# A change to a kernel

A Trainium2 kernel in raw Bass. Each change is traced through the code before it is run; then its result is given, and at the end why.

## The inputs

From the reference program:

~~~python
D_MODEL = 1024
BATCH = 1
SEQ = 256
DEPTH = 4
N_MIXERS = 3
EPS = 1e-6
SB_HEAD_DIM = 64
SB_HEADS = D_MODEL // SB_HEAD_DIM
Q_BLOCK = 128
CHUNK = 128
SG_WIDTH = D_MODEL
SG_GROUPS = 8
SG_HEAD_DIM = SG_WIDTH // SG_GROUPS
SSM_GROUP = 16
SSM_GROUPS = D_MODEL // SSM_GROUP
SSM_STATE = 64
DT_MIN = 1e-3
DT_MAX = 1e-1
D_FF = 2816
CONV_K = 3
N_A = (DEPTH + 2) // 3
N_B = (DEPTH + 1) // 3
N_C = DEPTH // 3
DEPTH_2 = 1
GRID_W = 64
CTX_LEN = 256
ROPE_THETA = 10000.0
V_HEAD_DIM = 128
QK_NOPE_DIM = 128
QK_ROPE_DIM = 64
Q_LORA_RANK = 256
KV_LORA_RANK = 256
MLA_HEADS = D_MODEL // (2 * V_HEAD_DIM)
MLA_WIDTH = MLA_HEADS * V_HEAD_DIM
QK_HEAD_DIM = QK_NOPE_DIM + QK_ROPE_DIM
HGRN_KEY_DIM = 128
HGRN_VAL_DIM = 128
HGRN_HEADS = D_MODEL // (2 * HGRN_VAL_DIM)
HGRN_WIDTH = HGRN_HEADS * HGRN_KEY_DIM
CHUNK_2 = 64
MIX_WIDTH = MLA_WIDTH + HGRN_HEADS * HGRN_VAL_DIM
IN_COLS = sum(IN_SIZES)
D_FF_2 = -(-8 * D_MODEL // (3 * 256)) * 256
_drawn_inputs = setup_inputs
def setup_inputs(seed=0):
    out = dict(first_inputs(seed))
    for name, value in second_inputs(seed + 1).items():
        if name != "x":
            out[name + "_2"] = value
    return out
def setup_inputs(seed=0):
    import zlib
    import numpy as np
    out = dict(_drawn_inputs(seed))
    spreads = {}
    factors = {'sg_norm_g': 2.915,
     'ssm_lam_re': 8.0,
     'ssm_log_dt': 2.725,
     'ssm_b_re': 3.581,
     'ssm_b_im': 3.573,
     'ssm_c_re': 3.613,
     'ssm_c_im': 3.474,
     'ffn_conv_b': 4.426,
     'ctx_2': 4.007,
     'g_norm_mix_2': 3.686,
     'g_norm_ffn_2': 3.736,
     'g_q_norm_2': 8.0,
     'w_uq_2': 2.977,
     'g_kv_norm_2': 8.0,
     'lb_fwd_2': 7.446,
     'lb_bwd_2': 8.0,
     'g_hgrn_norm_2': 8.0}
    for name, (base, spread) in spreads.items():
        noise = np.random.default_rng([zlib.crc32(name.encode()), seed]).standard_normal(out[name].shape)
        drawn = base * np.exp(spread * noise) if base else spread * noise
        out[name] = __import__('jax').numpy.asarray(drawn.astype(out[name].dtype))
    for name, factor in factors.items():
        out[name] = (out[name] * factor).astype(out[name].dtype)
    return out
~~~

## The kernel

This version passes the check below. Parts that the changes do not touch are left out, as marked.

~~~python
from contextlib import ExitStack
import numpy as np
import concourse.bass as bass
from concourse import mybir
F32 = mybir.dt.float32
R32 = mybir.dt.float32r
BF16 = mybir.dt.bfloat16
ALU = mybir.AluOpType
ACT = mybir.ActivationFunctionType
AX = mybir.AxisListType
P = 128
T = 256
# ... lines 13 to 41 left out
def quarters(d):
    first, second, whole = slice(0, CH // 2), slice(CH // 2, CH), slice(0, CH)
    return ((first, whole), (second, second)) if d == 0 else ((first, first), (second, whole))
# ... lines 45 to 56 left out
CI, CNU, CNO, CON, CMK, CTR, CRT, CTB, CRO = 0, 128, 256, 384, 512, 640, 768, 832, 896
# ... lines 58 to 60 left out
CH = 64
# ... lines 62 to 79 left out
        self.bank = 0
def program(nc, wst, mst, crow, vec, cst, xin, sgw, sgb, sbc, ctxin, ropes, out):
    with ExitStack() as ctx:
# ... lines 83 to 96 left out
        CST = sb("CST", [P, NCST])
# ... lines 98 to 102 left out
        SM = sb("SM", [P, 512])
        PS = ctx.enter_context(nc.psum_tensor("PS", [P, 8, 512], F32))
        def ar(off, *shape):
            n = int(np.prod(shape))
            v = AR[:, off:off + n]
            if len(shape) == 2:
                return v.rearrange("p (a b) -> p a b", b=shape[1])
            if len(shape) == 3:
                return v.rearrange("p (a b c) -> p a b c", b=shape[1], c=shape[2])
            return v
        ident, negU, negones, ones = (CST[:, o:o + P] for o in (CI, CNU, CNO, CON))
# ... lines 114 to 117 left out
        SCP = SM[:, 256:512].rearrange("p (k s) -> p k s", s=32)
# ... lines 119 to 128 left out
        RMS = SM[:, 0:T]
        RSTD = SM[:, T:2 * T]
# ... lines 131 to 136 left out
        RMSC, RCOL = SM[:, 248:250], SM[:, 250:252]
# ... lines 138 to 170 left out
        PH, NN, SIN1, COS1, PH2, ARE, AIM = (SM[:, 8 + 32 * i:40 + 32 * i] for i in range(7))
# ... lines 172 to 175 left out
        AR64, AI64, JRE, JIM, JA, JB, JC, JD = (SM[:, 32 * i:32 * i + 32] for i in range(8))
# ... lines 177 to 184 left out
        GL = [ar(10240 + 4096 * d, 2, 4, T) for d in range(2)]
        HV = ar(0, 4, 512)
# ... lines 187 to 191 left out
        RC = ar(MW + 1024, 512)
        RQ = ar(MW + 1536, T)
        PB = ar(4096, 2, 512)
        PT = ar(5120, 512)
        RP = ar(MW + 2048, 2, T)
        RT = [AR[0:64, MW + 2560:MW + 3584], AR[0:64, 4096:5120]]
        CB = [ar(o, 4, T) for o in (16384, 2048)]
        CA1 = [ar(o, 4, T) for o in (17408, 8192)]
# ... lines 200 to 206 stand in the diff
        KD = [GL[d][:, 0] for d in range(2)]
# ... lines 208 to 213 stand in the diff
                 "conv1", "silu_ready", "hid_ready", "hh_ready", "hl_ready", "x_in2", "gain_in", "square", "square_sum", "col_sum", "rmsc_ready",
                 "rcol_ready", "diag_ready", "row_sum", "rstd_row", "conv2", "gu_ready", "y_out", "acc_taken", "acc_ready", "setup",
                 "zc_ready", "ex_ready", "ln_ready", "sp_ready", "wb_ready", "sc_ready", "c_ready", "o_ready",
                 "gss_ready", "grms_ready", "grstd_ready", "gvn_ready", "mix_ready", "gs_ready", "gtril",
                 "gy_ready", "glu_sig", "glu_mul", "link", "s5_step", "s5_dt", "s5_den", "s5_bt", "s5_set", "s5_c2", "s5_k0",
# ... lines 219 to 230 stand in the diff
        @block.sync
        def _(sp):
            sp.dma_start(VEC[:, 0:GAINS], vec[:, 0:GAINS]).then_inc(S["gain_in"], 16)
            sp.dma_start(XT[:, 0:4, :], xin[:, 0:4, :]).then_inc(S["x_in"], 16)
            sp.dma_start(raw[:, 0, :], wst[0]).then_inc(w_loaded[0], 16)
            sp.dma_start(XT[:, 4:8, :], xin[:, 4:8, :]).then_inc(S["x_in2"], 16)
            sp.dma_start(CST[:, :], cst).then_inc(S["const_in"], 16)
            sp.dma_start(VEC[:, GAINS:], vec[:, GAINS:]).then_inc(S["vec_in"], 16)
# ... lines 239 to 261 left out
            def late(n):
# ... lines 263 to 268 left out
                elif n > 9 or n < 8:
                    sp.wait_ge(S["ml_used"], n - 1)
# ... lines 271 to 291 left out
        def _(act):
            t = Tally()
            def split_hi(s, it=None):
# ... lines 295 to 299 left out
                act.activation(whi[:, r, :], raw[:, u % RING, :], ACT.Copy).then_inc(S["w_hi"], 1)
# ... lines 301 to 324 left out
            def norm(shift=None, at=0):
                rms()
                for k in range(KT):
                    act.wait_ge(S["xn_ready"], t.xn + 1)
                    t.xn += 1
                    if shift is None:
                        act.activation(XH[:, k, at:at + T], XN[:, k, :], ACT.Copy).then_inc(S["op_hi"], 1)
# ... lines 332 to 345 left out
            def scales():
# ... lines 347 to 351 left out
                if t.free == 8:
                    act.wait_ge(S["ml_used"], 9)
                    act.activation(CRMS, CSS, ACT.Sqrt, bias=vcol("eps", 0), scale=1.0 / D).then_inc(S["ctx_rms"], 1)
            def norm_twice():
# ... lines 356 to 358 left out
                act.wait_ge(S["second"], 1)
                act.activation(R2, R2, ACT.Sqrt, bias=vcol("eps", 0), scale=1.0 / D).then_inc(S["second_rms"], 1)
# ... lines 361 to 379 left out
            def ffn(layer, conv=True, aside=None, tail=None, then=None):
# ... lines 381 to 398 left out
                def hidden(h, it=None):
# ... lines 400 to 403 left out
                    act.activation(HH[:, :, :], HID, ACT.Copy).then_inc(S["hh_ready"], 1)
# ... lines 405 to 445 left out
            def silu_row(n):
                act.wait_ge(S["c_in"], 16 * n)
                act.activation(CROW, CROW, ACT.Silu).then_inc(S["c_row"], 1)
# ... lines 449 to 532 left out
            def turned(ph):
# ... lines 534 to 536 left out
                for ri in range(2):
                    act.activation(BX[ph][ri], PS[:, 2 * ri:2 * ri + 2, :].rearrange("p a (k n) -> p (a k) n", n=P),
                                   ACT.Copy).then_inc(S["s5_b"], 1)
            def state_space(i):
# ... lines 541 to 549 left out
                act.activation(K0T, PS[:, 7, 0:256].rearrange("p (k n) -> p k n", n=32), ACT.Copy)\
# ... lines 551 to 553 left out
                for b in range(4):
# ... lines 555 to 558 left out
                    act.activation(XH[:, 2 * b:2 * b + 2, T:2 * T], y, ACT.Copy).then_inc(S["op_hi"], 1)
# ... lines 560 to 573 left out
            def last_mixer():
                def wide(n):
                    return 4 + 2 * (n % 2)
                def taken(dst, src, **kw):
                    act.activation(dst, src, ACT.Copy, **kw).then_inc(S["wide_taken"], 1)
# ... lines 579 to 598 left out
                def gates(d, i):
                    step()
                    b = wide(t.wide)
                    for s in range(2):
                        a = act.activation(GK[d][:, s, 2 * i:2 * i + 2, :], PS[:, b:b + 2, s * T:(s + 1) * T], ACT.Copy)
# ... lines 604 to 619 left out
                def decays(d, part):
                    b, mid = CB[d], GL[d][:, 1]
                    if part == 0:
                        act.wait_ge(S["d1_ready"], d + 1)
                        act.activation(KA[d], mid, ACT.Exp, scale=-1.0).then_inc(S["e1_ready"], 1)
                        last = 0 if d else CH - 1
                        act.activation(EL[d], b.rearrange("p h (c t) -> p h c t", c=4)[:, :, :, last], ACT.Exp)\
# ... lines 627 to 657 left out
                act.activation(QN, PS[:, 0:2, :].rearrange("p a (b c) -> p (a b) c", b=2), ACT.Copy, scale=scale)\
                    .then_inc(S["q_out"], 1)
                act.activation(QR[0:64], PS[0:64, 2:4, :].rearrange("p a (b c) -> p (a b) c", b=2), ACT.Copy,
# ... lines 661 to 691 left out
                for i in range(2):
# ... lines 693 to 695 left out
                    taken(HV[:, :, 256 * i:256 * i + 256], PS[:, b:b + 2, :].rearrange("p a (c f) -> p (a c) f", c=2))
                    if i == 0:
                        act.wait_ge(S["wide_taken"], t.wide - 1)
                        act.activation(HG, HG, ACT.Silu).then_inc(S["hg_ready"], 1)
                        split_hi(t.s)
                        t.s += 1
                act.wait_ge(S["mla_om"], 8)
                for k in range(4):
                    a = act.activation(XH[:, k, 0:T], QN[:, k, :], ACT.Copy)
# ... lines 705 to 710 stand in the diff
                for b in range(2):
                    act.wait_ge(S["h_sum"], b + 1)
                    act.activation(W3[:, 512 * b:512 * b + 512], PS[:, 2 + b, :], ACT.Sqrt, bias=vcol("eps", 0),
                                   scale=1.0 / P).then_inc(S["h_rms"], 1)
                for b in range(2):
                    act.wait_ge(S["h_y"], 3 + b)
                    act.activation(XH[:, 4 + 2 * b:6 + 2 * b, 0:T],
                                   W1[:, 512 * b:512 * b + 512].rearrange("p (h t) -> p h t", h=2), ACT.Copy)\
# ... lines 719 to 730 left out
            act.dma_start(CROW, crow).then_inc(S["c_in"], 16)
# ... lines 732 to 742 left out
            act.dma_start(CROW, crow).then_inc(S["c_in"], 16)
# ... lines 744 to 754 left out
        def _(dve):
# ... lines 756 to 797 left out
            def scales():
# ... lines 799 to 802 left out
                for c in range(2):
                    ins = dve.tensor_scalar(DG[:, c * P:(c + 1) * P], ident, RCOL[:, c:c + 1], None, ALU.mult)
                ins.then_inc(S["diag_ready"], 1)
                if t.free == 7:
                    dve.wait_ge(S["ctx_rms"], 1)
                    dve.reciprocal(CINV, CRMS).then_inc(S["ctx_inv"], 1)
# ... lines 809 to 812 left out
                if t.free == 8:
                    dve.wait_ge(S["ctx_inv"], 1)
                    for c in range(2):
                        ins = dve.tensor_scalar(DG[:, c * P:(c + 1) * P], ident, CINV[:, c:c + 1], None, ALU.mult)
                    ins.then_inc(S["ctx_diag"], 1)
            def scaled(dst, scale=1.0):
                used(t.u)
                dve.scalar_tensor_tensor(dst, PS[:, 4 + t.pp % 2, :].rearrange("p (a b) -> p a b", a=2), scale,
                                         RSTD.unsqueeze(1).broadcast_to([P, 2, T]), ALU.mult, ALU.mult)\
# ... lines 822 to 824 left out
            def gains_twice():
# ... lines 826 to 828 left out
                dve.tensor_tensor(GG[:, :, 1], fg, fg, ALU.mult).then_inc(S["gains2"], 1)
            def norm_twice():
# ... lines 831 to 833 left out
                dve.tensor_tensor(R2, PS[:, 6, 2:4], R11, ALU.mult).then_inc(S["second"], 1)
                dve.wait_ge(S["second_rms"], 1)
# ... lines 836 to 838 left out
                for dg, scale in ((DG, I12), (DG1, I1)):
                    for c in range(2):
                        ins = dve.tensor_scalar(dg[:, c * P:(c + 1) * P], ident, scale[:, c:c + 1], None, ALU.mult)
                    ins.then_inc(S["row_diag"], 1)
                dve.wait_ge(S["row_twice"], 1)
# ... lines 844 to 853 left out
                dve.wait_ge(S["row_twice"], 2)
# ... lines 855 to 867 left out
            def modulated(n, bank):
                dve.wait_ge(S["mod_sum"], n + 1)
                dve.tensor_tensor(MODV[:, 16 * n:16 * n + 16, :].rearrange("p (q c) r -> p q c r", c=4),
                                  PS[:, bank, 0:32].rearrange("p (c q r) -> p q c r", q=4, r=2),
                                  VEC[:, VC["b_mod"] + 16 * n:VC["b_mod"] + 16 * n + 16]
                                  .rearrange("p (q c) -> p q c", c=4).unsqueeze(3).broadcast_to([P, 4, 4, 2]),
                                  ALU.add).then_inc(S["mod_vec"], 1)
            def modulated_gain(i):
# ... lines 876 to 878 left out
                g = VEC[:, VC[name]:VC[name] + KT].unsqueeze(2).broadcast_to([P, KT, r])
                dve.scalar_tensor_tensor(MODG[:, i, :, 0:r], sc, 1.0, g, ALU.add, ALU.mult).then_inc(S["mod_gain"], 1)
            def late_rows(n):
                if n in (0, 9):
                    dve.wait_ge(S["c_row"], n // 9 + 1)
# ... lines 884 to 888 left out
                ins.then_inc(S["ml_used"], 1)
            def late_sums():
                dve.wait_ge(S["ml_used"], 17)
# ... lines 892 to 895 left out
            def context_squares(n):
# ... lines 897 to 900 left out
                ins.then_inc(S["ml_used"], 1)
            def context_operand(p):
                if p == 0:
                    dve.wait_ge(S["ctx_in"], 32)
                    dve.wait_ge(S["ctx_row"], 1)
# ... lines 906 to 1085 left out
            def gating(i):
# ... lines 1087 to 1096 left out
                for c in range(2):
                    dve.tensor_tensor_reduce(GJ[:, c, :], GV[:, c, :], GV[:, c, :], 1.0, 0.0, ALU.mult, ALU.add,
                                             SM[:, c:c + 1]).then_inc(S["gss_ready"], 1)
                dve.wait_ge(S["grms_ready"], 1)
                dve.reciprocal(SM[:, 4:6], SM[:, 2:4]).then_inc(S["grstd_ready"], 1)
# ... lines 1102 to 1140 left out
            def link(ins):
                links[0] += 1
                ins.then_inc(S["link"], 1)
                dve.wait_ge(S["link"], links[0])
            def state_space(i):
# ... lines 1146 to 1162 left out
                def products(s):
# ... lines 1164 to 1168 left out
                    tok = slice(64 * (s % 2), 64 * (s % 2) + 64)
# ... lines 1170 to 1178 left out
                def scans(s):
# ... lines 1180 to 1201 left out
                    if s == 7:
                        dve.wait_ge(S["rot_ready"], 8)
                        dve.tensor_tensor(wk[1], wk[1], ts, ALU.mult)
                        dve.tensor_tensor(wk[3], wk[3], tc, ALU.mult).then_inc(S["x5_last"], 1)
# ... lines 1206 to 1250 left out
            def last_mixer():
# ... lines 1252 to 1320 left out
                def differences(d):
                    b = CB[d].rearrange("p h (c t) -> p (h c) t", t=CH)
                    mid, end = (CH // 2, 0) if d else (CH // 2 - 1, CH - 1)
                    for tt, at in ((GL[d][:, 1], mid), (GL[d][:, 0], end)):
                        ins = dve.tensor_tensor(tt.rearrange("p h (c t) -> p (h c) t", t=CH), b,
                                                b[:, :, at:at + 1].broadcast_to([P, 16, CH]), ALU.subtract)
# ... lines 1327 to 1329 left out
                def queries(d):
                    dve.wait_ge(S["e1_ready"], 4 * d + 4)
                    dve.wait_ge(S["wide_taken"], 13)
                    link(dve.tensor_tensor(QA[d], QA[d], HQ, ALU.mult))
                    link(dve.tensor_tensor(EQ[d], EQ[d], HQ, ALU.mult))
                def keys(d):
                    dve.wait_ge(S["e2_ready"], d + 1)
                    link(dve.tensor_tensor(KA[d], KA[d], GK[d][:, 0], ALU.mult))
                    dve.tensor_tensor(KD[d], KD[d], GK[d][:, 0], ALU.mult).then_inc(S["qk_ready"], 1)
                    dve.wait_ge(S["qk_ready"], d + 1)
                link(dve.memset(M64, 1.0))
                link(dve.memset(M64.rearrange("p (a b) -> p a b", b=CH)[:, :, 0:1], 0.0))
# ... lines 1342 to 1354 left out
                keys(0)
                cos, sin = RP[0:64, 0, :], RP[0:64, 1, :]
                def b4(v):
                    return v.unsqueeze(1).broadcast_to([64, 4, T])
                ahead(t.u)
                t.u += 1
                for i, (x, rot, cc, ss) in enumerate((
# ... lines 1362 to 1365 left out
                    link(dve.tensor_tensor(ta, x, cc, ALU.mult))
# ... lines 1367 to 1369 left out
                for i in range(10):
# ... lines 1371 to 1388 left out
                    if i == 6:
                        queries(0)
                queries(1)
                keys(1)
                kwt = W1, W2
                for d in range(2):
                    dve.wait_ge(S["kwt"], d + 1)
                    dve.tensor_copy(kwt[d], PS[:, 2 * d:2 * d + 2, :].rearrange("p a b -> p (a b)"))\
                        .then_inc(S["kwt_out"], 1)
# ... lines 1398 to 1440 stand in the diff
                ins.then_inc(S["op_lo"], 1)
                dve.wait_ge(S["hg_ready"], 1)
                hg = HG.rearrange("p h t -> p (h t)")
                for b in range(2):
                    dve.wait_ge(S["h_sq"], b + 1)
                    dve.scalar_tensor_tensor(W1[:, 512 * b:512 * b + 512], PS[:, b, :], vcol("g_on", 0),
                                             hg[:, 512 * b:512 * b + 512], ALU.mult, ALU.mult)\
                        .then_inc(S["h_y"], 1)
                for b in range(2):
                    c = slice(512 * b, 512 * b + 512)
                    dve.wait_ge(S["h_rms"], b + 1)
                    link(dve.reciprocal(W3[:, c], W3[:, c]))
                    dve.wait_ge(S["h_y"], 2)
                    dve.tensor_tensor(W1[:, c], W1[:, c], W3[:, c], ALU.mult).then_inc(S["h_y"], 1)
                for b in range(2):
                    dve.wait_ge(S["h_y"], 3 + b)
# ... lines 1457 to 1472 left out
            dve.tensor_copy(IDB[:, :], ident).then_inc(S["setup"], 1)
# ... lines 1474 to 1503 left out
        def _(pe):
            t = Tally()
            def product(dst, stat, mov, first, last, **kw):
                (sh, sl), (mh, ml) = stat, mov
                pe.matmul(dst, sh, mh, start=first, stop=False, **kw)
                pe.matmul(dst, sh, ml, start=False, stop=False, **kw)
                return pe.matmul(dst, sl, mh, start=False, stop=last, **kw)
# ... lines 1511 to 1522 left out
            def modulation_turned(n, bank):
                pe.wait_ge(S["mod_rows"], n + 1)
                rows = ident.rearrange("p (q r) -> p q r", r=32)[:, :, 0:2]
                for c in range(4):
                    mm = pe.matmul(PS[:, bank, 8 * c:8 * c + 8], MROW[:, c * P:(c + 1) * P], rows,
# ... lines 1528 to 1562 left out
            def scale_sums(unit, m, k):
# ... lines 1564 to 1577 left out
                if (unit, m, k, t.free) == (1, 1, 5, 8):
                    pe.wait_ge(S["ctx_diag"], 1)
                    for c in range(2):
                        mm = pe.matmul(PS[:, 6, c * P:(c + 1) * P], ones, DG[:, c * P:(c + 1) * P], start=True, stop=True)
                    mm.then_inc(S["ctx_row"], 1)
# ... lines 1583 to 1589 left out
            def sums_twice():
                kw = dict(skip_group_check=True)
                pe.wait_ge(S["gains2"], 1)
                pe.matmul(PS[:, 6, :], ZB[:, 0:P], ZB[:, :], start=True, stop=False, **kw)
                for mp in range(4):
                    pe.wait_ge(S["sq_ready"], 4 * t.norm + mp + 1)
                    for k in (2 * mp, 2 * mp + 1):
                        for c in range(2):
                            mm = pe.matmul(PS[:, 6, c:4:2], SQ[:, k, c * P:(c + 1) * P], GG[:, k, :],
                                           start=False, stop=(k == KT - 1), **kw)
                mm.then_inc(S["norm_sum"], 1)
                t.norm += 1
                for n, (dg, row) in enumerate(((DG, PS[:, 6, T:2 * T]), (DG1, PS[:, 7, 0:T]))):
                    pe.wait_ge(S["row_diag"], n + 1)
                    for c in range(2):
                        mm = pe.matmul(row[:, c * P:(c + 1) * P], ones, dg[:, c * P:(c + 1) * P], start=True, stop=True, **kw)
                    mm.then_inc(S["row_twice"], 1)
# ... lines 1607 to 1683 left out
            def attention():
# ... lines 1685 to 1691 left out
                kw = dict(skip_group_check=True)
                for p in range(10):
                    if p < 8:
# ... lines 1695 to 1701 left out
                        for first, last, queries in ((0, P, slice(0, T)), (P, T, slice(P, T))):
                            for i in range(2):
                                rows = slice(64 * i, 64 * i + 64)
# ... lines 1705 to 1708 left out
                    if 1 <= p < 9:
                        r = (p - 1) % 3
                        pe.wait_ge(S["sp_ready"], n0 + p)
                        for i in range(2):
                            b = PS[:, 2 * r + i, :]
                            s = SP[:, (p - 1) % 2, 384 * i:384 * i + 384]
                            pe.matmul(b[:, 0:T], negU, s[:, 0:T], start=False, stop=True, **kw)
                            pe.matmul(b[:, P:T], negones, s[:, T:T + P], start=False, stop=True, **kw)
                            mm = pe.matmul(b[:, T:T + P], negU, s[:, T:T + P], start=False, stop=True, **kw)
                        mm.then_inc(S["c_ready"], 1)
                    if p >= 2:
# ... lines 1720 to 1723 left out
                        for c in range(2):
                            for i in range(2):
                                f = (2 * h + i) * 64
                                wt = WB[:, h % 2, 384 * i + c * T:384 * i + T + c * P]
                                mm = pe.matmul(PS[64 * i:64 * i + 64, 6 + p % 2, c * P:T], V[:, c, f:f + 64], wt,
                                               start=(c == 0), stop=(c == 1), **kw)
# ... lines 1730 to 1750 left out
            def last_mixer():
# ... lines 1752 to 1758 left out
                def unit(kind, first=False):
                    b = pair()
                    slot = unit_ready(t.u)
                    if kind == "tokens":
                        for blk in range(4):
                            for k in range(KT):
                                mm = product(PS[:, b + blk // 2, (blk % 2) * 256:(blk % 2) * 256 + 256],
                                             x(k, blk * P, (blk + 1) * P), w(slot, k * 256, (k + 1) * 256),
# ... lines 1767 to 1798 left out
                for h in range(QHEADS):
                    for part, rows in ((0, P), (1, 64)):
                        for k in range(2):
                            c = 512 + 768 * k + (P * h if part == 0 else 512 + 64 * h)
                            mm = pe.matmul(PS[0:rows, 2 * part + h // 2, (h % 2) * T:(h % 2 + 1) * T],
                                           rw[:, c:c + rows], CQ[:, k, :], start=(k == 0), stop=(k == 1))
# ... lines 1805 to 1808 left out
                for i in range(4):
                    b = pair()
                    for j in range(2):
                        for k in range(2):
# ... lines 1813 to 1815 left out
                            else:
                                blk = 2 * (i - 2) + j
                                lhs, rhs = CKV[:, k, P * blk:P * blk + P], rw[:, D * k + 512:D * k + D]
# ... lines 1819 to 1828 left out
                def item(i):
                    if i < 8:
                        h, q = i // 2, slice((i % 2) * P, (i % 2 + 1) * P)
# ... lines 1832 to 1839 left out
                    if 1 <= i < 9:
# ... lines 1841 to 1844 left out
                        for k in range(4):
                            mm = pe.transpose(PS[:, 2, k * P:(k + 1) * P], PB[:, j % 2, k * P:(k + 1) * P], ident)
# ... lines 1847 to 1872 left out
                for d in range(2):
                    pe.wait_ge(S["kw_ready"], d + 1)
                    for blk in range(2):
                        for h in range(4):
                            mm = pe.transpose(PS[:, 2 * d + blk, h * P:(h + 1) * P],
                                              GK[d][:, 1, h, blk * P:(blk + 1) * P], ident)
                    mm.then_inc(S["kwt"], 1)
                unit("tokens")
                def start_states():
                    kwt = W1, W2
                    pe.wait_ge(S["wide_taken"], t.wide)
                    for d in range(2):
                        for h in range(4):
                            for blk in range(2):
                                mm = pe.matmul(PS[:, 6 + d, h * P:(h + 1) * P],
                                               kwt[d][:, blk * 512 + h * P:blk * 512 + (h + 1) * P],
                                               HV[:, 2 + blk, h * P:(h + 1) * P], start=(blk == 0), stop=(blk == 1))
                        mm.then_inc(S["s0_sum"], 1)
                pe.wait_ge(S["kwt_out"], 2)
# ... lines 1892 to 1944 stand in the diff
                        .then_inc(S["h_sum"], 1)
                pe.wait_ge(S["op_lo"], t.op + 1)
                for part in range(2):
                    for n in range(2):
                        b = 4 + (t.pp + n) % 2
                        slot = unit_ready(t.u + n)
                        if part == 0:
                            pe.matmul(PS[:, b, :], ZB[:, 0:P], ZB[:, :], start=True, stop=False, **kw)
                        for k in range(4 * part, 4 * part + 4):
                            if part and n == 0 and k % 2 == 0:
                                pe.wait_ge(S["op_lo"], t.op + k // 2)
                            for m in range(2):
                                mm = product(PS[:, b, m * T:(m + 1) * T], w(slot, k * 256 + m * P, k * 256 + m * P + P),
                                             x(k), False, k == KT - 1, **kw)
# ... lines 1959 to 1969 left out
            def turn(ph):
# ... lines 1971 to 1976 left out
                for ri, xb in enumerate(XB[ph]):
                    for k in range(KT):
                        mm = pe.matmul(PS[:, 2 * ri + k // 4, (k % 4) * P:(k % 4 + 1) * P],
                                       xb[:, 4 * k:4 * k + 4, :].rearrange("p q n -> p (q n)"), ident,
# ... lines 1981 to 1989 left out
            def state_space():
# ... lines 1991 to 2001 left out
                def inputs(b):
                    if b:
                        pe.wait_ge(S["bu_mult"], 2 * b)
                    for kk in range(2):
                        k = 2 * b + kk
                        for ri in range(2):
                            o = 256 * ri + 128 * kk
                            for ph in range(2):
                                for q in range(4):
                                    rows = slice(32 * q, 32 * q + 32)
                                    mm = pe.matmul(PS[:, q, o:o + 128], BX[1 - ph][ri][rows, k, :], U5[rows, k, ph:T:2],
                                                   start=(ph == 0), stop=(ph == 1), skip_group_check=True)
                    mm.then_inc(S["bu_ready"], 1)
                def outputs(s):
# ... lines 2016 to 2018 left out
                    kw = dict(skip_group_check=True)
                    if c == 0:
                        if b >= 2:
                            pe.wait_ge(S["y5_sum"], b - 1)
                        pe.matmul(bank, ZB[:, 0:P], ZB[:, :], start=True, stop=False, **kw)
                        for kk in range(2):
                            for q in range(4):
                                r = slice(32 * q, 32 * q + 32)
                                pe.matmul(bank[r, kk * T:kk * T + P], K0T[r, 2 * b + kk, :], U5[r, 2 * b + kk, 0:T:2],
                                          start=False, stop=False, **kw)
# ... lines 2029 to 2031 left out
                    else:
                        pe.wait_ge(S["x5_last"], 1)
                    n = 64 - c
                    for kk in range(2):
                        for i, (cm, cn, x5) in enumerate(((CRE, C2RE, 0), (CRE, C2RE, 2), (CIM, C2IM, 1), (CIM, C2IM, 3))):
                            for own in (True, False):
                                for q in range(4):
# ... lines 2039 to 2041 left out
                                    mm = pe.matmul(bank[32 * q:32 * q + 32, o:o + w], (cm if own else cn)[:, 8 * b + pos, :],
                                                   wk[x5][:, 64 * pos:64 * pos + w], start=False, stop=(i == 3), **kw)
# ... lines 2044 to 2078 left out
        def _(pool):
            links = [0]
            def link(ins):
                links[0] += 1
                ins.then_inc(S["s5_step"], 1)
                pool.wait_ge(S["s5_step"], links[0])
            def discretize():
                pool.wait_ge(S["col_sum"], 4)
                def b64(v):
                    return v.unsqueeze(2).broadcast_to([P, 32, 64])
                def b16(v):
                    return v.unsqueeze(2).broadcast_to([P, 32, 16])
# ... lines 2091 to 2109 left out
                for g in range(2):
                    r = slice(64 * g, 64 * g + 64)
                    h = slice(16 * g, 16 * g + 16)
# ... lines 2113 to 2202 left out
    both = np.stack([w_a.reshape(D, FT, P), w_g.reshape(D, FT, P)], axis=2).reshape(D, FT * 2 * P)
# ... lines 2204 to 2210 left out
def kernel(**inputs):
# ... lines 2212 to 2230 left out
    rows = lambda w: w.reshape(-1, P, w.shape[1]).transpose(1, 0, 2).reshape(P, -1)
# ... lines 2232 to 2290 left out
~~~

## The check

Each version is built for the chip and then run in the instruction-level simulator with its race detector on. The run must end, and the outputs must be finite and agree with the reference within bounds. A version can fail by a data race, a semaphore race, a deadlock, NaN or inf, wrong values, a read of memory that it has not written, or a refusal by the build. The simulator fills memory that was never written with NaN and refuses most reads of bytes that still belong to an earlier tile.

## Change 1, to the kernel above

~~~diff
--- before.py
+++ after.py
@@ -200,7 +200,7 @@
         W1, W2, W3 = AR[:, 3072:4096], AR[:, 4096:5120], AR[:, 18432:19456]
         M64 = VEC[:, VC["conv"]:VC["conv"] + 512]
         ST = ar(7168, 2, 4, P)
-        ATS = ar(12288, 2, 2, 256)
+        ATS = [ar(o, 2, 4, P) for o in (9216, 12288)]
         KDS = ar(13312, 2, 512)
         EQ, KA, RS = CB, CA1, CA1
         QA = [GL[d][:, 1] for d in range(2)]
@@ -208,6 +208,7 @@
         MX, NMX, PSM, PRS = (SM[:, 8 * i:8 * i + 8] for i in range(4))
         LBD = SM[:, 32:48].rearrange("p (d h r) -> p d h r", d=2, h=4)
         LBM, LBS, LBV, OML = (SM[:, 48 + 8 * i:56 + 8 * i].rearrange("p (d h) -> p d h", d=2) for i in range(4))
+        ELB = [SM[:, 112 + 4 * d:116 + 4 * d] for d in range(2)]
         EL = [SM[:, 80 + 16 * d:96 + 16 * d].rearrange("p (h c) -> p h c", c=4) for d in range(2)]
         names = ["const_in", "vec_in", "x_in", "sg_in", "s5_in", "w_hi", "w_lo", "w_used", "pp_taken",
                  "sq_ready", "norm_sum", "rms_ready", "rstd_ready", "xn_ready", "op_hi", "op_lo", "conv0",
@@ -219,12 +220,12 @@
                  "s5_angle", "s5_table", "s5_xb", "s5_turned", "s5_b", "bu_ready", "bu_mult",
                  "v_ready", "scan_ready", "rot_ready", "x5_ready", "jump", "jump_parts", "y5_ready", "y5_sum",
                  "gelu5", "silu_c", "scp_nil", "mod_rows", "mod_sum", "mod_vec", "ctx_in", "mod_gain",
-                 "c_in", "c_row", "x5_last", "ctx_rms", "ctx_inv", "ctx_diag", "ctx_row", "gains2", "second", "second_rms", "row_diag", "row_twice", "ml_in0", "ml_in1", "ml_used",
+                 "c_in", "c_row", "ats_nil", "x5_last", "ctx_rms", "ctx_inv", "ctx_diag", "ctx_row", "gains2", "second", "second_rms", "row_diag", "row_twice", "ml_in0", "ml_in1", "ml_used",
                  "normed", "wide_taken", "csq", "csum", "crms", "crinv", "cnormed", "kv_part", "q_out", "rot",
                  "roped", "mla_s", "mla_mx", "mla_p", "mla_pn", "mla_t", "mla_pt", "mla_o", "mla_om", "lb_d",
                  "lb_e", "hg_ready", "sig_ready", "f_ready", "lf_ready", "scan_r", "exp_r", "kw_ready",
                  "d1_ready", "e1_ready", "e2_ready", "qk_ready", "kwt", "kwt_out", "s0_sum", "s_ready",
-                 "at_sum", "kd_sum", "at_out", "kd_out", "su_sum", "h_out", "h_sq", "h_sum", "h_rms", "h_y"]
+                 "at_sum", "kd_sum", "at_out", "kd_out", "su_sum", "s_next", "cross_out", "eq_ready", "kd_ready", "h_out", "h_sq", "h_sum", "h_rms", "h_y"]
         S = {n: sem(n) for n in names}
         w_loaded = [sem(f"w_loaded{i}") for i in range(RING)]
         block = ctx.enter_context(nc.Block())
@@ -705,6 +706,21 @@
                 a.then_inc(S["op_hi"], 1)
                 t.u = OUT0
                 ahead(t.u)
+                def crossed(d):
+                    keys, queries = (slice(64 * e, 64 * e + 64) for e in (d, 1 - d))
+                    act.wait_ge(S["at_sum"], d + 1)
+                    act.activation(ATS[d][keys, :, :, queries],
+                                   PS[keys, 2 + 2 * d:4 + 2 * d, :].rearrange("p b (h q) -> p b h q", h=4)[:, :, :, queries],
+                                   ACT.Copy).then_inc(S["cross_out"], 1)
+                act.wait_ge(S["ats_nil"], 1)
+                crossed(0)
+                for d in range(2):
+                    act.wait_ge(S["s0_sum"], d + 1)
+                    act.activation(ST[:, d].rearrange("p h v -> p (h v)"), PS[:, 6 + d, :], ACT.Copy).then_inc(S["s_ready"], 1)
+                crossed(1)
+                for d in range(2):
+                    act.wait_ge(S["kd_sum"], d + 1)
+                    act.activation(KDS[:, d, :], PS[:, 6 + d, :], ACT.Copy).then_inc(S["kd_out"], 1)
                 act.wait_ge(S["h_out"], 1)
                 for b in range(2):
                     act.activation(W2[:, 512 * b:512 * b + 512], PS[:, b, :], ACT.Square).then_inc(S["h_sq"], 1)
@@ -1398,43 +1414,41 @@
                 t.u = OUT0
                 split_lo(t.s)
                 t.s += 1
-                link(dve.memset(ATS, 0.0))
-                n = 0
-                for i in range(4):
-                    for d in range(2):
-                        c = 3 - i if d else i
-                        r = slice(64 * (c % 2), 64 * (c % 2) + 64)
+                for d in range(2):
+                    ins = dve.memset(ATS[d], 0.0)
+                ins.then_inc(S["ats_nil"], 1)
+                dve.wait_ge(S["ats_nil"], 1)
+                def through(d):
+                    dve.wait_ge(S["at_sum"], d + 1)
+                    el = EL[d].rearrange("p h (b e) -> p h b e", e=2)
+                    eq = EQ[d].rearrange("p h (b e t) -> p h b e t", e=2, t=CH)[:, :, :, 1 - d, :]
+                    dve.tensor_tensor(eq, eq, el[:, :, :, d:d + 1].broadcast_to([P, 4, 2, CH]), ALU.mult)\
+                        .then_inc(S["eq_ready"], 1)
+                    k = KD[d][:, :, P * d + CH * d:P * d + CH * d + CH]
+                    dve.tensor_tensor(k, k, el[:, :, d, 1 - d:2 - d].broadcast_to([P, 4, CH]), ALU.mult).then_inc(S["kd_ready"], 1)
+                    link(dve.tensor_tensor(ELB[d], el[:, :, d, 0], el[:, :, d, 1], ALU.mult))
+                def masked(d):
+                    a4 = PS[:, 2 + 2 * d:4 + 2 * d, :].rearrange("p b (h q) -> p b h q", h=4)
+                    for e in range(2):
+                        r = slice(64 * e, 64 * e + 64)
                         mask = CST[r, CTB:CTB + CH] if d else tril[r, r]
-                        dve.wait_ge(S["at_sum"], n + d + 1)
-                        a4 = lambda v: v.rearrange("p (h t) -> p h t", h=4)
                         for rows, cols in quarters(d):
                             rr = slice(r.start + rows.start, r.start + rows.stop)
-                            w = cols.stop - cols.start
-                            ins = dve.tensor_tensor(a4(ATS[rr, d, c % 2, :])[:, :, cols], a4(PS[rr, 2 + d, 0:256])[:, :, cols],
-                                                    mask[rows, cols].unsqueeze(1).broadcast_to([CH // 2, 4, w]),
-                                                    ALU.mult)
-                        ins.then_inc(S["at_out"], 1)
-                    if i == 0:
-                        for d in range(2):
-                            dve.wait_ge(S["s0_sum"], d + 1)
-                            dve.tensor_copy(ST[:, d].rearrange("p h v -> p (h v)"), PS[:, 6 + d, :])\
-                                .then_inc(S["s_ready"], 1)
-                    for d in range(2):
-                        c = 3 - i if d else i
-                        r = slice(64 * (c % 2), 64 * (c % 2) + 64)
-                        n += 1
-                        if i < 3:
-                            dve.wait_ge(S["kd_sum"], n)
-                            dve.tensor_copy(KDS[r, d, :], PS[r, 4 + d, :]).then_inc(S["kd_out"], 1)
-                    for d in range(2):
-                        c = 3 - i if d else i
-                        if i < 3:
-                            dve.wait_ge(S["su_sum"], 2 * i + d + 1)
-                            for h in range(4):
-                                ins = dve.scalar_tensor_tensor(
-                                    ST[:, d, h, :], ST[:, d, h, :], EL[d][:, h, c:c + 1],
-                                    PS[:, 6 + d, h * P:(h + 1) * P], ALU.mult, ALU.add)
-                            ins.then_inc(S["s_ready"], 1)
+                            cc = slice(r.start + cols.start, r.start + cols.stop)
+                            ins = dve.tensor_tensor(
+                                ATS[d][rr, :, :, cc], a4[rr, :, :, cc],
+                                mask[rows, cols].unsqueeze(1).unsqueeze(1).broadcast_to([CH // 2, 2, 4, cols.stop - cols.start]),
+                                ALU.mult)
+                    ins.then_inc(S["at_out"], 1)
+                for d in range(2):
+                    through(d)
+                    masked(d)
+                for d in range(2):
+                    dve.wait_ge(S["su_sum"], d + 1)
+                    for h in range(4):
+                        ins = dve.scalar_tensor_tensor(ST[:, d, h, :], ST[:, d, h, :], ELB[d][:, h:h + 1],
+                                                       PS[:, 2 + 2 * d, h * P:(h + 1) * P], ALU.mult, ALU.add)
+                    ins.then_inc(S["s_next"], 1)
                 dve.wait_ge(S["op_hi"], t.op + 1)
                 for k in range(4):
                     ins = dve.tensor_tensor(XL[:, k, 0:T], QN[:, k, :], XH[:, k, 0:T].bitcast(F32), ALU.subtract)
@@ -1892,53 +1906,62 @@
                 kw = dict(skip_group_check=True)
                 for b in range(2):
                     pe.matmul(PS[:, b, :], ZB[:, 0:P], ZB[:, :], start=True, stop=False, **kw)
-                for i in range(4):
-                    for d in range(2):
-                        c = 3 - i if d else i
-                        r = slice(64 * (c % 2), 64 * (c % 2) + 64)
-                        tok = slice(CH * c, CH * c + CH)
-                        if i == 0:
-                            pe.wait_ge(S["qk_ready"], 2)
+                def scores(d):
+                    pe.wait_ge(S["qk_ready"], d + 1)
+                    for c in range(4):
+                        e = 64 * (c % 2)
                         for h in range(4):
                             for rows, cols in quarters(d):
-                                key = slice(tok.start + rows.start, tok.start + rows.stop)
-                                query = slice(tok.start + cols.start, tok.start + cols.stop)
                                 mm = pe.matmul(
-                                    PS[r.start + rows.start:r.start + rows.stop, 2 + d,
-                                       h * CH + cols.start:h * CH + cols.stop],
-                                    KA[d][:, h, key], QA[d][:, h, query], start=True, stop=True)
-                        mm.then_inc(S["at_sum"], 1)
-                    if i == 0:
-                        start_states()
-                    for d in range(2):
-                        c = 3 - i if d else i
-                        r = slice(64 * (c % 2), 64 * (c % 2) + 64)
-                        tok = slice(CH * c, CH * c + CH)
-                        if i < 3:
-                            for h in range(4):
-                                mm = pe.matmul(PS[r, 4 + d, h * P:(h + 1) * P], KD[d][:, h, tok], ident,
-                                               start=True, stop=True)
-                            mm.then_inc(S["kd_sum"], 1)
-                    for d in range(2):
-                        c = 3 - i if d else i
-                        r = slice(64 * (c % 2), 64 * (c % 2) + 64)
-                        tok = slice(CH * c, CH * c + CH)
-                        n = 2 * i + d + 1
-                        pe.wait_ge(S["at_out"], n)
-                        pe.wait_ge(S["s_ready"], n)
+                                    PS[e + rows.start:e + rows.stop, 2 + 2 * d + c // 2,
+                                       h * P + e + cols.start:h * P + e + cols.stop],
+                                    KA[d][:, h, CH * c + rows.start:CH * c + rows.stop],
+                                    QA[d][:, h, CH * c + cols.start:CH * c + cols.stop], start=True, stop=True)
+                    for blk in range(2):
+                        a, z = (CH * (2 * blk + e) for e in (d, 1 - d))
                         for h in range(4):
-                            o = PS[:, h // 2, (h % 2) * T + CH * c:(h % 2) * T + CH * c + CH]
-                            pe.matmul(o, ST[:, d, h, :], EQ[d][:, h, tok], start=False, stop=False, **kw)
-                            mm = pe.matmul(o, HV[:, c // 2, h * P:(h + 1) * P], ATS[:, d, c % 2, h * CH:(h + 1) * CH],
-                                           start=False, stop=(i == 3), **kw)
-                        if i == 3 and d == 1:
-                            mm.then_inc(S["h_out"], 1)
-                        if i < 3:
-                            pe.wait_ge(S["kd_out"], n)
-                            for h in range(4):
-                                mm = pe.matmul(PS[:, 6 + d, h * P:(h + 1) * P], KDS[r, d, h * P:(h + 1) * P],
-                                               HV[r, c // 2, h * P:(h + 1) * P], start=True, stop=True)
-                            mm.then_inc(S["su_sum"], 1)
+                            mm = pe.matmul(PS[CH * d:CH * d + CH, 2 + 2 * d + blk, h * P + CH * (1 - d):h * P + CH * (2 - d)],
+                                           KD[d][:, h, a:a + CH], EQ[d][:, h, z:z + CH], start=True, stop=True)
+                    mm.then_inc(S["at_sum"], 1)
+                def out(h, blk):
+                    return PS[:, h // 2, (h % 2) * T + P * blk:(h % 2) * T + P * blk + P]
+                def from_state(d, blk, last=False):
+                    for h in range(4):
+                        mm = pe.matmul(out(h, blk), ST[:, d, h, :], EQ[d][:, h, P * blk:P * blk + P], start=False, stop=last, **kw)
+                    return mm
+                def within(d):
+                    pe.wait_ge(S["at_out"], d + 1)
+                    pe.wait_ge(S["cross_out"], d + 1)
+                    for blk in range(2):
+                        for h in range(4):
+                            pe.matmul(out(h, blk), HV[:, blk, h * P:(h + 1) * P], ATS[d][:, blk, h, :], start=False, stop=False, **kw)
+                scores(0)
+                start_states()
+                scores(1)
+                for d in range(2):
+                    pe.wait_ge(S["s_ready"], d + 1)
+                    pe.wait_ge(S["eq_ready"], d + 1)
+                    from_state(d, d)
+                pe.wait_ge(S["s_ready"], 2)
+                for d in range(2):
+                    pe.wait_ge(S["kd_ready"], d + 1)
+                    for h in range(4):
+                        mm = pe.matmul(PS[:, 6 + d, h * P:(h + 1) * P], KD[d][:, h, P * d:P * d + P], ident, start=True, stop=True)
+                    mm.then_inc(S["kd_sum"], 1)
+                within(0)
+                pe.wait_ge(S["at_out"], 2)
+                pe.wait_ge(S["cross_out"], 2)
+                for d in range(2):
+                    pe.wait_ge(S["kd_out"], d + 1)
+                    for h in range(4):
+                        mm = pe.matmul(PS[:, 2 + 2 * d, h * P:(h + 1) * P], KDS[:, d, h * P:(h + 1) * P],
+                                       HV[:, d, h * P:(h + 1) * P], start=True, stop=True)
+                    mm.then_inc(S["su_sum"], 1)
+                within(1)
+                for d in range(2):
+                    pe.wait_ge(S["s_next"], d + 1)
+                    mm = from_state(d, 1 - d, last=True)
+                mm.then_inc(S["h_out"], 1)
                 for b in range(2):
                     pe.wait_ge(S["h_sq"], b + 1)
                     pe.matmul(PS[:, 2 + b, :], ones, W2[:, 512 * b:512 * b + 512], start=True, stop=True)\
~~~

### Trace

1. Hunks in order.
 - ATS becomes two `[P,2,4,P]` tensors at AR 9216..10240 and 12288..13312. It was one at 12288..13312.
 - ELB takes SM 112..120, next to EL at 80..112.
 - Semaphores ats_nil, s_next, cross_out, eq_ready and kd_ready are added.
 - ACT gains `crossed(d)` (banks 2+2d and 3+2d into ATS), the ST copies (banks 6, 7) and the KDS copies (banks 6, 7).
 - DVE gets two memsets, `through`, `masked`, and one state update per direction, replacing the four-step loop.
 - PE gets `scores`, `from_state`, `within`, one transpose set and one state product per direction.

2. Does scores(0) start too early? It waits `qk_ready >= d + 1`, so 1 for d=0. On DVE, `keys(0)` raises qk_ready to 1 before `queries(0)`, which runs at i == 6 and writes QA[0] and EQ[0]. By that wait alone the read would race. Just above, however, PE executes `pe.wait_ge(S["kwt_out"], 2)`. DVE issues the kwt copies after `queries(1)` and `keys(1)`, whose links and qk_ready wait have completed. That wait closes it for both directions.

3. PSUM banks before the scores. Banks 0..3 held the kwt transposes, read by DVE under kwt_out, so the ZB writes to 0, 1 and scores(0) to 2, 3 are ordered. scores(1) writes banks 4, 5, where `unit("tokens")` may have left results that ACT takes. `start_states()` sits between scores(0) and scores(1) and waits `wide_taken >= t.wide`. Banks 6, 7 are covered by the same wait.

4. Score placement.
 - d=0, c=1, e=64: first quarter gives partitions 64..96, bank 2, columns h*128+64..128. Second gives partitions 96..128, columns 96..128 of the head. c=3 goes to bank 3.
 - Cross, d=0, blk=0: a=0, z=64, partitions 0..64, columns 64..128. For d=1, blk=1: a=192, z=128, partitions 64..128, bank 5, columns 0..64.
 - These regions are disjoint, and each is a `start=True, stop=True` write, so a cleared bit in a finished region does not alter data.

5. Is any unwritten PSUM read? `masked(0)` reads rows 0..32 × 0..64, 32..64 × 32..64 and the same shifted by 64, exactly the quarters written. `crossed(0)` reads keys 0..64, queries 64..128, exactly the cross block. `crossed(1)` reads keys 64..128, queries 0..64. The rest of ATS is never copied and must be zero; both memsets precede `ats_nil`, and ACT waits on it. The second memset carries the increment; the VectorE queue is strict FIFO. DVE itself waits before masked.

6. The arithmetic of `through`. EL index is (h, 2b+e). For d=0, eq is chunks 1 and 3, scaled by EL of chunks 0 and 2. For d=1, chunks 0 and 2 are scaled by EL of 1 and 3. The cross product uses EQ and KD before scaling, and through waits `at_sum >= d+1`, which follows the cross matmuls. KD: d=0 takes tokens 0..64 times EL of chunk 1; d=1 takes 192..256 times EL of chunk 2 (`el[:, :, 1, 0:1]`). ELB is the product over block d. Decay across a two-chunk block is therefore right both ways.

7. State flow. ACT copies bank 6 after s0_sum 1 and bank 7 after 2, giving s_ready 1, 2. PE runs from_state(0,0) and from_state(1,1) with eq_ready. It waits s_ready 2, then kd_ready, and overwrites banks 6, 7 with `KD[d][:, h, P*d:P*d+P]` transposed. ACT copies them to KDS. Tokens of block d on partitions meet `HV[:, d, ...]`, K=128. The result goes to banks 2 and 4, after at_out 2 and cross_out 2, so all readers of those banks are done. DVE updates ST after su_sum; the earlier from_state reads of ST lie before that increment, and matmuls complete in order. Last, from_state(0,1) and from_state(1,0) follow s_next. Each output block gets both directions' state and within terms once.

8. Same-engine hazards on DVE. ELB is written under `link`, read much later as a pointer scalar. EQ and KD were completed by links or by qk_ready. Masked does not read through's outputs.

9. Deadlock? ACT: ats_nil, at_sum 1, s0_sum 1, 2, at_sum 2, kd_sum 1, 2, h_out. PE emits at_sum 1, s0_sum, at_sum 2 without needing any of the new ACT results; then s_ready and eq_ready, both reachable. DVE: at_sum 1, 2, su_sum 1, 2. su_sum needs at_out 2, cross_out 2, kd_out; all come from earlier positions. ats_nil follows `split_lo(t.s)`; the matching split_hi(t.s) stands before ACT's XH copies. No cycle appears. Every new semaphore has one incrementing engine.

10. Later bank reuse: h_sum writes banks 2, 3 and the output projection banks 4, 5. PE has passed s_next 2, so DVE has read 2 and 4; banks 3, 5 were released by at_out and cross_out.

11. ACT against DVE in one bank. `crossed(0)` and `masked(0)` both read banks 2, 3, partitions 0..64 included, both released by at_sum 1, with no semaphore between them. The Trainium skill's PSUM page says read with read collides in one bank × quadrant. In the nearby code, DVE waits h_sq before reading a bank that ACT squared. Does it occur here? ACT starts `crossed(0)` at once, 512 elements per partition, about (172+512)/1.2 ≈ 570 ns. DVE first runs `through(0)`: 512, then 256 elements, plus a linked small op, upward of 1 µs. For d=1, ACT does two ST copies between, while DVE has four masked ops plus through(1). The reads are thus apart by likely timing only. They carry no data dependency, since both only read; the ATS elements they write are disjoint. This remains a real exposure.

12. Operand legality: masked shapes are `[32,2,4,w]` for all three operands; in the PS and ATS operands b and h strides merge (512 = 4*128). No DVE instruction has two PSUM inputs. Start partitions are multiples of 32, and masks share the rows' partitions.

13. Space. ATS[0] at 9216..10240 lies after CA1[1] (8192..9216) and before GL[0] (10240..12288). The owners of 9216..10240 (perhaps GK, HQ, HG or QN) are in lines left out. SM 112..120 is clear of the printed EL; OML ends at 80. Nothing printed clashes.

14. Weighing: the algebra, waits and bank releases close. The riskiest new access is the unordered ACT/DVE read pair in banks 2..5, followed by ATS[0]'s hidden neighbours. The pair writes nothing shared and likely falls apart in time; the forecast is a pass, with a bank conflict as the leading alternative. The early scores read is closed by `pe.wait_ge(S["kwt_out"], 2)`.

Verdict before the run: it passes the check (chance of passing: 66 in 100).

### Result

The version failed with a data race.

~~~text
PsumBankConflict: PSUM bank conflict (core 0): DVE READ(PS) and the earlier Activation READ(PS) both use PSUM bank 2, partitions 0-31, and nothing orders them: the earlier instruction is Activation instruction #831 and engine DVE is only synchronized with Activation instructions through #824.
Prior Instruction I-2094 : ACT Activation wait:S[at_sum]>=1 out=[dt.float32@AR_set+9280:[[20480, 64], [128, 8], [1, 64]]] in=[dt.float32@PS_set+1088:[[4096, 64], [128, 8], [1, 64]], 0, 1, 0] func=ActivationFunctionType.Copy  update:S[cross_out]++1
Current Instruction I-4476 : DVE TensorTensor wait:S[link]>=86 out=[dt.float32@AR_set+9216:[[20480, 32], [128, 8], [1, 64]]] in=[dt.float32@PS_set+1024:[[4096, 32], [128, 8], [1, 64]], dt.float32@CST_set+640:[[960, 32], [0, 2], [0, 4], [1, 64]]] op=AluOpType.mult 
~~~

## Trying a fix

Step 11 found it: ACT's `crossed(0)` read of PS bank 2, released by `at_sum>=1`, and DVE's `masked(0)` TensorTensor read overlap on partitions 0-31 unordered. `masked` must wait for `cross_out >= d + 1`; this also orders the same pair in banks 4 and 5.

~~~diff
--- before.py
+++ after.py
@@ -1429,4 +1429,5 @@
                     link(dve.tensor_tensor(ELB[d], el[:, :, d, 0], el[:, :, d, 1], ALU.mult))
                 def masked(d):
+                    dve.wait_ge(S["cross_out"], d + 1)
                     a4 = PS[:, 2 + 2 * d:4 + 2 * d, :].rearrange("p b (h q) -> p b h q", h=4)
                     for e in range(2):
~~~

ACT raises `cross_out` once per direction, on the read itself, so the wait orders both pairs. No cycle follows: `crossed(1)` needs only `ats_nil`, `s0_sum` and `at_sum`, and PE raises these without waiting for `at_out`. Banks 6 and 7 are read by ACT alone here. The remaining risk is a fault that the first one hid, such as an owner of AR 9216..10240 or SM 112..120 in left-out lines, or wrong values. Chance of passing: 82 in 100.

The patched version passed the check.

The run confirms that the wait removes the conflict and leaves no other failure under the check; the patched version was not run on a chip. It cures the fault with more order than needed: the half with `e = 1 - d` reads partitions that `crossed(d)` does not, and now loses that overlap. The same wait orders the pair in bank 3, which needs it as bank 2 does. Correction to the forecast: "PE raises these" is false for `ats_nil`, which DVE raises.

## Why change 1 failed

The PSUM page of the Trainium skill counts reads against reads in one bank and quadrant as a collision, so disjoint columns do not help. Before the change, DVE alone read the score banks.

The failing version could harm a chip whenever the reads overlap. That page reports error 1004 and wrong read data, and an overlap in this kernel was not run.

The trace in hindsight. Step 11 found the right pair and rule, then discounted them: "The reads are thus apart by likely timing only." It assumed that an estimated gap could stand in for an order. `at_sum` only sets the earliest start of both reads, and ACT can reach its wait late.

The printed waits were enough to show that the pair is unordered. In the failing version `masked` contains no `wait_ge` at all, `through` waits only on `at_sum` and DVE's own `link`, and `cross_out` is waited on only by PE, in `within` and before the KDS products. Step 14 carried the error on by forecasting a pass over the unordered pair.

The 512 elements for the ACT copy, the quarter placements and the decay factors hold. The run of the patched version also showed no clash at AR 9216..10240, which step 14 ranked as the next risk, or at SM 112..120. The `d = 1` twin, `crossed(1)` against the `e = 1` part of `masked(1)` on partitions 64-127, was unordered too; likely it would be refused as well. The patched version orders it by the same wait.

To carry over. When a change splits the evacuation of one PSUM bank between ScalarE and VectorE, list for each bank and 32-partition quadrant the accesses of both engines, reads included, and require that semaphores order each pair, directly or through another engine. Disjoint columns, read-only access and estimated durations give no order.
